# A change to a kernel

A Trainium2 kernel in raw Bass. Each change is traced through the code before it is run; then its result is given, and at the end why.

## The inputs

From the reference program:

~~~python
D_MODEL = 1024
BATCH = 1
SEQ = 512
DEPTH = 1
D_MIX = D_MODEL
D_A = D_MIX // 2
D_B = D_MIX - D_A
CHUNK = 128
H_A = 4
HD_A = D_A // H_A
H_B = 4
HD_B = D_B // H_B
CONV_W = 31
D_FF = 4 * D_MODEL
IN_COLS = 2 * D_A + 2 * D_B
EPS = 1e-6
HEAD_DIM = 64
DSA_HEADS = 8
DIFF_HEADS = 4
DIFF_DIM = 64
IDX_HEADS = 8
IDX_DIM = 64
TOPK_MAX = 256
D_FF_2 = 4 * D_MODEL
ROPE_THETA = 10000.0
Q_BLOCK = 128
NEG = -1e30
DSA_W = DSA_HEADS * HEAD_DIM
DIFF_W = DIFF_HEADS * 2 * DIFF_DIM
MIX_W = DSA_W + DIFF_W
IN_SIZES = (DSA_W, DSA_W, DSA_W,
            IDX_HEADS * IDX_DIM, IDX_DIM, IDX_HEADS,
            DIFF_W, DIFF_W, DIFF_W)
IN_COLS_2 = int(sum(IN_SIZES))
SPLIT_POINTS = tuple(int(v) for v in np.cumsum(IN_SIZES)[:-1])
f32 = jnp.float32
_drawn_inputs = setup_inputs
def setup_inputs(seed=0):
    out = dict(first_inputs(seed))
    for name, value in second_inputs(seed + 1).items():
        if name != "x":
            out[name + "_2"] = value
    return out
def setup_inputs(seed=0):
    import zlib
    import numpy as np
    out = dict(_drawn_inputs(seed))
    spreads = {}
    factors = {'sgu_ln_g': 9.54,
     'sgu_ln_b': 23.607,
     'conv_ln_b': 3.391,
     'g_post_mix_2': 3.989,
     'g_pre_mlp_2': 12.617,
     'g_post_mlp_2': 45.136,
     'g_diff_sub_2': 12.129,
     'lambda_q1_2': 43.528,
     'lambda_k1_2': 200.0,
     'lambda_q2_2': 2.781,
     'sgu_b': 3.059}
    for name, (base, spread) in spreads.items():
        noise = np.random.default_rng([zlib.crc32(name.encode()), seed]).standard_normal(out[name].shape)
        drawn = base * np.exp(spread * noise) if base else spread * noise
        out[name] = __import__('jax').numpy.asarray(drawn.astype(out[name].dtype))
    for name, factor in factors.items():
        out[name] = (out[name] * factor).astype(out[name].dtype)
    return out
~~~

## The kernel

This version passes the check below. Parts that the changes do not touch are left out, as marked.

~~~python
from contextlib import ExitStack
import math
import numpy as np
import concourse.bass as bass
from concourse import mybir
F32 = mybir.dt.float32
F32R = mybir.dt.float32r
ALU = mybir.AluOpType
ACT = mybir.ActivationFunctionType
P = 128
D = 1024
S = 512
KT = D // P
TB = S // P
FF = 4 * D
FT = FF // P
FH = FT // 2
TAPS = 31
PAD = TAPS - 1
HEADS = 8
HD = 64
TOPK = 128
DIFF_HEADS = 4
EPS = 1e-6
NEG = -1e30
TAKEN = -3e38
LAM_INIT = 0.8 - 0.6 * math.exp(0.0)
IDX_SCALE = (8 ** -0.5) * (64 ** -0.5)
ATT_SCALE = 64 ** -0.5
SLOTS = 4
POOL_TILES = 2
C_GLU = 0
C_V = C_GLU + 8
C_U = C_V + 4
C_OUT1 = C_U + 4
C_FF1 = C_OUT1 + 8
C_IDXK = C_FF1 + 4 * FH
C_QI = C_IDXK + 1
C_QD = C_QI + 4
C_KD = C_QD + 4
C_VD = C_KD + 4
C_VA = C_VD + 4
C_QA = C_VA + 4
C_KA = C_QA + 4
C_OUT2 = C_KA + 4
C_FF2 = C_OUT2 + 8
CHUNKS = C_FF2 + 4 * FH
E_V, E_U, E_OUT1 = 8, 12, 16
E_FF1 = E_OUT1 + 16
E_P2 = E_FF1 + 2 * FH
E_VD = E_P2 + 13
E_VA = E_VD + 4
E_QA = E_VA + 4
E_OUT2 = E_QA + 8
E_FF2 = E_OUT2 + 8
DIFF_TILES = DIFF_HEADS * TB
TILES = DIFF_TILES + HEADS * TB
STEPS_AFTER = (2, 1, 2, 1, 2, 1, 1, 1)
def tile_of(n):
    if n < DIFF_TILES:
        return True, n // TB, n % TB
    return False, (n - DIFF_TILES) // TB, n % TB
def score_tile(n):
    return 2 * n if n < DIFF_TILES else DIFF_TILES + n
COLS = {}
# ... lines 66 to 71 left out
NCOLS = _at
ROW_LNG, ROW_LNB, ROW_BS, ROW_LAM = 0, S, 2 * S, 3 * S
NROWS = 3 * S + 4 * HD
def build(nc, a):
    ctx = ExitStack()
    with ctx:
        place = [nc.sbuf_base + (-nc.sbuf_base) % 64]
        def size(shape):
            return 4 * int(np.prod(shape[1:]))
        def at(name, shape, dt, offset):
            return nc.alloc_sbuf_tensor_at(name, shape, dt, offset=offset)
        def sb(name, shape, dt=F32):
            offset = place[0]
            place[0] += size(shape) + (-size(shape)) % 32
            return at(name, shape, dt, offset)
        def sem(name):
            return ctx.enter_context(nc.semaphore(name))
# ... lines 89 to 92 left out
        wh = [sb(f"wh{i}", [P, 1024], F32R) for i in range(SLOTS)]
        wl = [sb(f"wl{i}", [P, 1024], F32R) for i in range(SLOTS)]
        uh_at = place[0]
        uh = sb("uh", [P, FH, S], F32R)
        ul_at = place[0]
        ul = sb("ul", [P, FH, S], F32R)
# ... lines 99 to 114 left out
        tmb = [sb(f"tmb{i}", [P, S]) for i in range(4)]
# ... lines 116 to 126 left out
        vg = at("vg", [P, TB, 512], F32, uh_at + half + 8192)
# ... lines 128 to 131 left out
        rows = at("rows", [P, NROWS], F32, behind)
        gpad = at("gpad", [P, 4, PAD + S], F32, behind + 7296)
# ... lines 134 to 155 left out
        bank = [ctx.enter_context(nc.psum_tensor(f"bank{i}", [P, S], F32)) for i in range(8)]
        NB = bank[7]
# ... lines 158 to 160 left out
        raw_loaded = [sem(f"raw_loaded{i}") for i in range(SLOTS)]
        high_ready, split_ready, chunk_done = sem("high_ready"), sem("split_ready"), sem("chunk_done")
        slot_open = sem("slot_open")
        consts_ready, sguw_masked = sem("consts_ready"), sem("sguw_masked")
        sums_done, sd_ready, diag_ready, bc_done, bc_used = (
            sem("sums_done"), sem("sd_ready"), sem("diag_ready"), sem("bc_done"), sem("bc_used"))
        xh_ready, xl_ready, sq_ready, sq_added = sem("xh_ready"), sem("xl_ready"), sem("sq_ready"), sem("sq_added")
        evacuated, down_out = sem("evacuated"), sem("down_out")
        dve_chain = sem("dve_chain")
        sig_ready, glu_ready, conv_step = sem("sig_ready"), sem("glu_ready"), sem("conv_step")
        centered, cm_ready, head_sq, silu_ready = (
            sem("centered"), sem("cm_ready"), sem("head_sq"), sem("silu_ready"))
        u_ready, v_stats, v_std, v_factor, v_normed, v_done = (
            sem("u_ready"), sem("v_stats"), sem("v_std"), sem("v_factor"), sem("v_normed"), sem("v_done"))
        mixed, mix_used = sem("mixed"), sem("mix_used")
        mixa_high, mixa_low, mixb_high, mixb_low = (
            sem("mixa_high"), sem("mixa_low"), sem("mixb_high"), sem("mixb_low"))
        square_ready, uh_ready, ul_ready = sem("square_ready"), sem("uh_ready"), sem("ul_ready")
        natural_done = sem("natural_done")
        gain_ready, second_mean, lam_dots, x3_ready = (
            sem("gain_ready"), sem("second_mean"), sem("lam_dots"), sem("x3_ready"))
        tables_scaled, rope_step, rope_ready = sem("tables_scaled"), sem("rope_step"), sem("rope_ready")
        rope_moved = [sem("rope_moved_even"), sem("rope_moved_odd")]
        ki_ready, ki_moved, wi_transposed, wnat_ready = (
            sem("ki_ready"), sem("ki_moved"), sem("wi_transposed"), sem("wnat_ready"))
        logit_done, relu_out, score_step, top_step = (
# ... lines 187 to 193 left out
        def col(name, k, n=1):
            return cols[:, COLS[name] + k:COLS[name] + k + n]
        block = ctx.enter_context(nc.Block())
        @block.sync
        def _(sp):
            stream = a["wstream"]
            for k in range(KT):
                for c in {0: (0,), 1: (1,), 7: (2,)}.get(k, ()):
                    sp.dma_start(raw[c][:], stream[c]).then_inc(raw_loaded[c], 16)
                sp.dma_start(x[:, k], a["xT"][k]).then_inc(x_loaded[k], 16)
            sp.dma_start(raw[3][:], stream[3]).then_inc(raw_loaded[3], 16)
            with sp.Fori(1, CHUNKS // SLOTS) as i:
                for c in range(SLOTS):
                    sp.wait_ge(split_ready, i * SLOTS + (c - SLOTS + 1))
                    sp.dma_start(raw[c][:], stream[bass.ds(i * SLOTS + c, 1), :, :].rearrange("a p n -> (a p) n")
                                 ).then_inc(raw_loaded[c], 16)
            for n in range(CHUNKS // SLOTS * SLOTS, CHUNKS):
                sp.wait_ge(split_ready, n - SLOTS + 1)
                sp.dma_start(raw[n % SLOTS][:], stream[n]).then_inc(raw_loaded[n % SLOTS], 16)
            vector_tiles = KT - POOL_TILES
            for k in range(vector_tiles):
# ... lines 215 to 222 left out
        def _(pool):
            nc.gpsimd.memset(ident[:], 0.0).then_inc(consts_ready, 1)
            nc.gpsimd.memset(mask[:], 0.0).then_inc(consts_ready, 1)
            nc.gpsimd.memset(center[:], -1.0 / P).then_inc(consts_ready, 1)
            pool.wait_ge(consts_ready, 3)
            nc.gpsimd.affine_select(out=ident[:], in_=ident[:], compare_op=ALU.not_equal, fill=1.0, base=0,
                                    pattern=[[-1, P]], channel_multiplier=1).then_inc(consts_ready, 1)
            nc.gpsimd.affine_select(out=center[:], in_=center[:], compare_op=ALU.not_equal, fill=1.0 - 1.0 / P,
                                    base=0, pattern=[[-1, P]], channel_multiplier=1).then_inc(consts_ready, 1)
            nc.gpsimd.affine_select(out=mask[:, S - P:], in_=mask[:, S - P:], compare_op=ALU.is_ge, fill=NEG,
                                    base=0, pattern=[[-1, P]], channel_multiplier=1).then_inc(consts_ready, 1)
            nc.gpsimd.memset(ones[:], 1.0).then_inc(consts_ready, 1)
            nc.gpsimd.memset(inv[:, 0:1], 1.0 / D).then_inc(consts_ready, 1)
            nc.gpsimd.memset(inv[:, 1:2], 1.0 / P).then_inc(consts_ready, 1)
            nc.gpsimd.memset(eps[:], EPS).then_inc(consts_ready, 1)
            nc.gpsimd.memset(gpad[:, :, 0:PAD], 0.0).then_inc(consts_ready, 1)
            def high(c):
                nc.gpsimd.tensor_scalar(wh[c][:], raw[c][:], 1.0, 1.0, ALU.mult, ALU.mult).then_inc(high_ready, 1)
            def low(c):
                nc.gpsimd.tensor_tensor(wl[c][:], raw[c][:], wh[c][:].bitcast(F32), ALU.subtract
                                        ).then_inc(split_ready, 1)
            for c in range(SLOTS):
                pool.wait_ge(raw_loaded[c], 16)
                high(c)
                pool.wait_ge(high_ready, c + 1)
                low(c)
            pool.wait_ge(sguw_loaded, 16)
            nc.gpsimd.affine_select(out=sguw[:], in_=sguw[:], compare_op=ALU.is_ge, fill=0.0, base=0,
                                    pattern=[[0, 4], [1, P]], channel_multiplier=-1).then_inc(sguw_masked, 1)
            def split_rounds(first, last):
                with pool.Fori(first, last) as i:
                    for c in range(SLOTS):
                        pool.wait_ge(raw_loaded[c], i * 16 + 16)
                        pool.wait_ge(chunk_done, i * SLOTS + (c - SLOTS + 1))
                        pool.sem_inc(slot_open, 1)
                        high(c)
                        pool.wait_ge(high_ready, i * SLOTS + (c + 1))
                        low(c)
            split_rounds(1, C_FF2 // SLOTS + 1)
            pool.wait_ge(bc_used, 13)
            pool.wait_ge(evacuated, E_FF2)
            pool.wait_ge(y_scaled, 1)
            for k in range(1, KT):
                nc.gpsimd.tensor_tensor(y[:, k], y[:, k], rb[:], ALU.mult).then_inc(y_scaled, 1)
            split_rounds(C_FF2 // SLOTS + 1, CHUNKS // SLOTS)
            for n in range(CHUNKS // SLOTS * SLOTS, CHUNKS):
                pool.wait_ge(raw_loaded[n % SLOTS], 16 * (n // SLOTS + 1))
                pool.wait_ge(chunk_done, n - SLOTS + 1)
                high(n % SLOTS)
                pool.wait_ge(high_ready, n + 1)
                low(n % SLOTS)
            pool.wait_ge(bc_used, 15)
            for j in range(POOL_TILES):
                k = KT - POOL_TILES + j
                nc.gpsimd.tensor_tensor(y[:, k], y[:, k], rb[:], ALU.mult).then_inc(pool_result, 1)
                pool.wait_ge(pool_result, 2 * j + 1)
                nc.gpsimd.tensor_tensor(x[:, k], x[:, k], y[:, k], ALU.add).then_inc(pool_result, 1)
        @block.tensor
        def _(pe):
            mm = nc.tensor.matmul
            def three(out, wh_, wl_, mh, ml, start, stop):
                mm(out, wh_, mh, start=start, stop=False)
                mm(out, wh_, ml, start=False, stop=False)
                return mm(out, wl_, mh, start=False, stop=stop)
            def chunk_transposed(s, out, mh, ml, operand=None, tiles0=0, start=True, stop=True, halfway=None):
                for k in range(8):
                    if operand is not None:
                        pe.wait_ge(operand[0], operand[1] + k + 1)
                    ks = slice(k * P, k * P + P)
                    last = three(out, wh[s][:, ks], wl[s][:, ks], mh[:, tiles0 + k], ml[:, tiles0 + k],
                                 start and k == 0, stop and k == 7)
                    if k == 3 and halfway is not None:
                        halfway()
                last.then_inc(chunk_done, 1)
            def group_natural(n0, b0, before, between=()):
                for j in range(4):
                    s = (n0 + j) % SLOTS
                    pe.wait_ge(split_ready, n0 + j + 1)
                    for t in range(TB):
# ... lines 302 to 311 left out
                        if j == 3 and t < 3:
                            last.then_inc(natural_done, 1)
                    last.then_inc(chunk_done, 1)
                    for stage in between[j:j + 1]:
                        stage()
# ... lines 317 to 331 left out
            def norm_sums(i, src, which, ready, count, src2=None):
                if i >= 1:
                    pe.wait_ge(bc_used, i)
                pe.wait_ge(ready, count)
                for t in range(TB):
                    last = mm(NB[:, t:t + 1], src[:, t * P:t * P + P], inv[:, which:which + 1], start=True, stop=True)
                if src2 is not None:
                    for t in range(TB):
                        last = mm(NB[:, 4 + t:5 + t], src2[:, t * P:t * P + P], inv[:, which:which + 1],
                                  start=True, stop=True)
                last.then_inc(sums_done, 1)
            def norm_spread(i):
                pe.wait_ge(diag_ready, i + 1)
                mm(NB[:], ones[:], diag[:].rearrange("p a b -> p (a b)"), start=True, stop=True).then_inc(bc_done, 1)
            def conv_center(h):
                if h:
                    pe.wait_ge(cm_ready, h)
                pe.wait_ge(conv_step, (h + 1) * TAPS)
                mm(bank[4][:], center[:], conv_a[:, h % 2], start=True, stop=False)
                mm(bank[4][:], center[:], conv_o[:, h % 2], start=False, stop=True).then_inc(centered, 1)
            def mix_tokens(h):
                if h == 0:
                    pe.wait_ge(sguw_masked, 1)
                    pe.wait_ge(v_done, TB)
                if h >= 2:
                    pe.wait_ge(mix_used, h - 1)
                out = bank[5 + h % 2]
                for c in range(TB):
                    mm(out[:, c * P:c * P + P], vg[:, c, h * P:h * P + P], sguw[:, h], start=True, stop=False)
                    last = mm(out[:, c * P:c * P + P], ones[0:1, :], rows[0:1, ROW_BS + h * P:ROW_BS + h * P + P],
                              start=False, stop=True)
                last.then_inc(mixed, 1)
            pe.wait_ge(consts_ready, 11)
            several(C_GLU, (0, 1), (xl_ready, 0), 7, lambda: norm_sums(0, ss, 0, sq_added, KT))
# ... lines 366 to 382 left out
                if m == 1:
                    norm_spread(2)
                if m == 2:
                    pe.wait_ge(rows_loaded, 16)
                    mix_tokens(0)
                    mix_tokens(1)
            mix_tokens(2)
            mix_tokens(3)
            def out1(side, m, ks):
                n = C_OUT1 + 4 * side + m
                pe.wait_ge(split_ready, n + 1)
                for o in range(2):
                    used = E_OUT1 + 8 * side + 2 * m + o
                    if ks[0] == 0:
                        pe.wait_ge(evacuated, used - 3)
                    for k in ks:
                        pe.wait_ge((mixa_low, mixb_low)[side], k + 1)
                        ws = slice(k * 256 + o * P, k * 256 + o * P + P)
                        last = three(bank[used % 4][:], wh[n % SLOTS][:, ws], wl[n % SLOTS][:, ws],
                                     uh[:, 4 * side + k], ul[:, 4 * side + k], k == 0, k == 3)
                if ks[-1] == 3:
                    last.then_inc(chunk_done, 1)
            for m in range(4):
                out1(0, m, range(4))
                if m == 0:
                    conv_center(2)
                if m == 1:
                    norm_sums(3, sq[0], 1, head_sq, 3)
                if m == 2:
                    norm_spread(3)
            conv_center(3)
            out1(1, 0, range(3))
            norm_sums(4, sq[1], 1, head_sq, 4)
            out1(1, 1, range(3))
            norm_spread(4)
            for m in range(2):
                out1(1, m, range(3, 4))
            for m in range(2, 4):
                out1(1, m, range(4))
            def feed_forward(c0, e0, down0, xl0, ul0, i, squares, together):
                for h in range(2):
                    up0 = c0 + 2 * FH * h
                    first = 0
                    if h == 0:
                        first = 1
                        if together:
                            several(up0, (0, 1, 2), (xl_ready, xl0), 7, lambda: norm_sums(i, ss, 0, sq_added, squares),
                                    evacuated_before=e0 - 4)
                        for c in range(3 if together else 0, 4):
                            pe.wait_ge(split_ready, up0 + c + 1)
                            pe.wait_ge(evacuated, e0 + c - 3)
                            chunk_transposed((up0 + c) % SLOTS, bank[c][:], xh, xl,
                                             operand=(xl_ready, xl0) if c == 0 else None,
                                             halfway=(lambda: norm_spread(i)) if together else None)
                            if c == 0:
                                norm_sums(i, ss, 0, sq_added, squares)
                            if c == 1:
                                norm_spread(i)
                    with pe.Fori(first, FH // 4) as r:
                        for c in range(4):
                            pe.wait_ge(split_ready, r * 4 + (up0 + c + 1))
                            pe.wait_ge(evacuated, r * 4 + (e0 + h * FH + c - 3))
                            chunk_transposed((up0 + c) % SLOTS, bank[c][:], xh, xl)
                    dn0 = up0 + FH
                    for c in range(4):
                        o, kk = divmod(c, 2)
                        pe.wait_ge(split_ready, dn0 + c + 1)
                        if kk == 0 and down0 + 8 * h:
                            pe.wait_ge(down_out, down0 + 8 * h + o - 1)
                        chunk_transposed((dn0 + c) % SLOTS, bank[4 + o][:], uh, ul, tiles0=8 * kk,
                                         operand=(ul_ready, ul0 + h * FH + 8 * kk) if o == 0 else None,
                                         start=kk == 0, stop=kk == 1)
                    with pe.Fori(1, 4) as r:
                        for c in range(4):
                            o, kk = divmod(c, 2)
                            pe.wait_ge(split_ready, r * 4 + (dn0 + c + 1))
                            if kk == 0:
                                pe.wait_ge(down_out, r * 2 + (down0 + 8 * h + o - 1))
                            chunk_transposed((dn0 + c) % SLOTS, bank[4 + o][:], uh, ul, tiles0=8 * kk,
                                             start=kk == 0, stop=kk == 1)
            feed_forward(C_FF1, E_FF1, 0, KT, 0, 5, 2 * KT, False)
            def project(n, u, operand=None):
                pe.wait_ge(split_ready, n + 1)
                pe.wait_ge(evacuated, E_P2 + u - 3)
                chunk_transposed(n % SLOTS, bank[u % 4][:], xh, xl, operand=operand)
            def logits(i0):
                for i in range(i0, i0 + 4):
                    tb, h = 1 + i // HEADS, i % HEADS
                    N = (tb + 1) * P
# ... lines 472 to 504 left out
            def scores(n):
                diff, h, tb = tile_of(n)
                N = (tb + 1) * P
# ... lines 508 to 522 left out
            def turn(n):
                diff, h, tb = tile_of(n)
                pe.wait_ge(probs_ready, n + 1)
                if n == DIFF_TILES:
                    pe.wait_ge(evacuated, E_OUT2)
                elif n:
                    pe.wait_ge(pT_ready, n if diff else n - 1)
                out = bank[3 if diff or n % 2 else 0]
                for j in range(tb + 1):
                    last = nc.tensor.transpose(out[:, j * P:j * P + P], probs[2 * (n % 3)][:, j * P:j * P + P], ident[:])
                last.then_inc(turned, 1)
# ... lines 534 to 597 left out
            for t in range(TB):
                ts = slice(t * P, t * P + P)
                mm(NB[:, t:t + 1], ss[:, ts], inv[:, 0:1], start=True, stop=False)
                last = mm(NB[:, t:t + 1], sq[1][:, ts], inv[:, 0:1], start=False, stop=True)
            last.then_inc(sums_done, 1)
            norm_spread(14)
        @block.scalar
        def _(act):
            A = nc.scalar.activation
            act.dma_start(cols[:], a["cols"]).then_inc(cols_loaded, 16)
            def norm_sd(i):
                act.wait_ge(sums_done, i + 1 if i < 7 else i)
                A(sd[:, 0:TB], NB[:, 0:TB], ACT.Sqrt, bias=eps[:]).then_inc(sd_ready, 1)
            def norm_rb(i, out, first=None):
                act.wait_ge(bc_done, i + 1)
                if first is not None:
                    act.wait_ge(*first)
                A(out[:], NB[:], ACT.Copy).then_inc(bc_used, 1)
            squares = [0]
            def square(src, scale=1.0):
                i = squares[0]
                if i >= 2:
                    act.wait_ge(sq_added, i - 1)
                A(sq[i % 2][:], src, ACT.Square, scale=scale).then_inc(sq_ready, 1)
                squares[0] += 1
# ... lines 623 to 628 left out
            act.dma_start(sguw[:], a["sguw"]).then_inc(sguw_loaded, 16)
            act.dma_start(rows[:], a["rows"].partition_broadcast(P)).then_inc(rows_loaded, 16)
            norm_sd(0)
            norm_rb(0, rb)
            def sigmoid(j):
                act.wait_ge(evacuated, 2 * j + 2)
                A(tmb[j][:], tmp[j][:], ACT.Sigmoid).then_inc(sig_ready, 1)
            def head_in(h):
                act.wait_ge(centered, h + 1)
                if h >= 2:
                    act.wait_ge(bc_used, h)
                    act.wait_ge(sums_done, h)
                A(cm[:, h % 2], bank[4][:], ACT.Copy).then_inc(cm_ready, 1)
                act.wait_ge(cm_ready, h + 1)
                if h < 2:
                    act.wait_ge(sq_added, KT)
                A(sq[h % 2][:], cm[:, h % 2], ACT.Square).then_inc(head_sq, 1)
            def head_out(h):
                act.wait_ge(bc_used, h + 2)
                if h >= 2:
                    act.wait_ge(mixb_low, h - 1)
                A(tmb[2 + h % 2][:], tmp[2 + h % 2][:], ACT.Silu, scale=col("conv_g", h), bias=col("conv_lb", h)
                  ).then_inc(silu_ready, 1)
                act.wait_ge(silu_ready, h + 1)
                A(uh[:, 4 + h], tmb[2 + h % 2][:], ACT.Copy).then_inc(mixb_high, 1)
            def u_gelu(j):
                act.wait_ge(evacuated, E_U + j + 1)
                A(ug[:, j], tmp[j % 2][:], ACT.Gelu).then_inc(u_ready, 1)
            def v_gelu(t):
                if t < 3:
                    act.wait_ge(natural_done, t + 1)
                else:
                    act.wait_ge(chunk_done, C_V + 4)
                A(vg[:, t], bank[t][:], ACT.Gelu, scale=rn1[:, t:t + 1]).then_inc(evacuated, 1)
            def a_high(h):
                act.wait_ge(mix_used, h + 1)
                A(uh[:, h], tmb[h % 2][:], ACT.Copy).then_inc(mixa_high, 1)
            sigmoid(0)
            sigmoid(1)
# ... lines 668 to 672 left out
            for t in range(TB):
                v_gelu(t)
            act.wait_ge(v_stats, TB)
            A(mvs[:, :, 2:3], mvs[:, :, 1:2], ACT.Sqrt, bias=eps[:]).then_inc(v_std, 1)
            head_in(1)
            norm_sd(2)
            act.wait_ge(v_factor, 1)
            for t in range(TB):
                A(vg[:, t], vg[:, t], ACT.Identity, scale=mvs[:, t, 3:4], bias=mvs[:, t, 4:5]).then_inc(v_normed, 1)
            u_gelu(0)
            u_gelu(1)
# ... lines 684 to 696 left out
            for k in range(KT):
                act.wait_ge(evacuated, E_OUT1 + 8 + k + 1)
                A(xh[:, k], x[:, k], ACT.Copy, scale=col("norm2", k)).then_inc(xh_ready, 1)
                if k == 0:
# ... lines 701 to 706 left out
            def hidden(e0, u0):
                for h in range(2):
                    with act.Fori(0, FH // 4) as r:
                        for c in range(4):
                            act.wait_ge(evacuated, r * 4 + (e0 + h * FH + c + 1))
                            if u0 or h:
                                act.wait_ge(ul_ready, r * 4 + (u0 + h * FH + c - 3))
                            A(tmb[c][:], tmp[c][:], ACT.Square).then_inc(square_ready, 1)
                            A(uh[:, bass.ds(r * 4 + c, 1), :].rearrange("p a n -> p (a n)"), tmp[c][:], ACT.Square
                              ).then_inc(uh_ready, 1)
# ... lines 717 to 730 left out
            def move_rope(g, dst, m):
                act.wait_ge(rope_ready, g + 1)
                for hh in range(4):
                    for part in range(2):
                        p0 = 64 * (hh % 2) + 32 * part
                        act.dma_start(dst[p0:p0 + 32, 2 * m + hh // 2], ropey[32 * hh:32 * hh + 32, g % 2, part]
                                      ).then_inc(rope_moved[g % 2], 16)
# ... lines 738 to 745 left out
            def relu(i0):
                for i in range(i0, i0 + 4):
                    N = (2 + i // HEADS) * P
                    act.wait_ge(logit_done, i + 1)
                    if i >= 4:
                        act.wait_ge(score_step, i - 3)
                    else:
                        act.wait_ge(sq_added, 4 * KT)
                    A(relus[i % 4][:, 0:N], bank[4 + i % 4][:, 0:N], ACT.Relu).then_inc(relu_out, 1)
            def natural(dst, n0, before):
                for t in range(TB):
                    if t < 3:
                        act.wait_ge(natural_done, before + t + 1)
                    else:
                        act.wait_ge(chunk_done, n0 + 4)
                    A(dst[:, t], bank[(1 + t) % 4][:], ACT.Copy, scale=rn1[:, t:t + 1]).then_inc(evacuated, 1)
# ... lines 762 to 773 left out
            def exp(n):
                diff, h, tb = tile_of(n)
                N = (tb + 1) * P
                for e in range(2 if diff else 1):
                    slot = 2 * (n % 3) + e
                    act.wait_ge(shifted, score_tile(n) + e + 1)
                    A(probs[slot][:, 0:N], probs[slot][:, 0:N], ACT.Exp, scale=-1.0, bias=soft[:, slot:slot + 1],
                      accum_out=soft[:, 8 + slot:9 + slot]).then_inc(exp_done, 1)
            def keep_turned(n):
                diff, h, tb = tile_of(n)
                N = (tb + 1) * P
                act.wait_ge(turned, n + 1)
                if n >= 2:
                    act.wait_ge(pv_done, n - 1)
                else:
                    act.wait_ge(score_step, 24)
                A(pT[n % 2][:, 0:N], bank[3 if diff or n % 2 else 0][:, 0:N], ACT.Copy).then_inc(pT_ready, 1)
            def keep_output(h):
                act.wait_ge(pv_done, 4 * (h + 1))
                if h == 0:
                    act.wait_ge(ki_moved, 64)
                    act.wait_ge(rope_ready, 6)
                if h >= 2:
                    act.wait_ge(sums_done, 6 + h)
                A(kept[h][:], bank[6][:], ACT.Copy).then_inc(o_kept, 1)
                act.wait_ge(o_kept, h + 1)
                A(sq[h % 2][:], kept[h][:], ACT.Square).then_inc(head_sq, 1)
# ... lines 801 to 859 left out
        def _(dve):
            V = nc.vector
            chain = [0]
            def link(ins):
                chain[0] += 1
                ins.then_inc(dve_chain, 1)
                dve.wait_ge(dve_chain, chain[0])
            def mul(out, p, q):
                return V.tensor_tensor(out, p, q, ALU.mult)
            squares = [0]
            lows = [0]
            def add_square(acc, first):
                i = squares[0]
                dve.wait_ge(sq_ready, i + 1)
                if first:
                    V.tensor_copy(acc[:], sq[i % 2][:]).then_inc(sq_added, 1)
                else:
                    dve.wait_ge(sq_added, i)
                    V.tensor_tensor(acc[:], acc[:], sq[i % 2][:], ALU.add).then_inc(sq_added, 1)
                squares[0] += 1
            def low_part(k, src, gain):
                dve.wait_ge(xh_ready, lows[0] + 1)
                V.scalar_tensor_tensor(out=xl[:, k], in0=src, scalar=gain, in1=xh[:, k].bitcast(F32),
                                       op0=ALU.mult, op1=ALU.subtract).then_inc(xl_ready, 1)
                lows[0] += 1
            def low_of(k, src):
                dve.wait_ge(xh_ready, lows[0] + 1)
                V.tensor_tensor(xl[:, k], src, xh[:, k].bitcast(F32), ALU.subtract).then_inc(xl_ready, 1)
                lows[0] += 1
            def spread(i, r):
                if i:
                    dve.wait_ge(bc_done, i)
                V.tensor_tensor(diag[:], ident[:].unsqueeze(1).to_broadcast([P, TB, P]),
                                r.unsqueeze(2).to_broadcast([P, TB, P]), ALU.mult).then_inc(diag_ready, 1)
            def norm_diag(i, keep=None):
                dve.wait_ge(sd_ready, i + 1)
                if i:
                    dve.wait_ge(diag_ready, i)
                link(V.reciprocal(rn[:, 0:TB], sd[:, 0:TB]))
                if keep is not None:
                    link(V.tensor_copy(keep[:], rn[:, 0:TB]))
                spread(i, rn[:, 0:TB])
# ... lines 902 to 908 left out
            def value(j):
                dve.wait_ge(chunk_done, C_GLU + 2 * j + 1)
                mul(gpad[:, j, PAD:], bank[(2 * j) % 4][:], rb[:]).then_inc(evacuated, 1)
            def gate(j):
                dve.wait_ge(chunk_done, C_GLU + 2 * j + 2)
                mul(tmp[j][:], bank[(2 * j + 1) % 4][:], rb[:]).then_inc(evacuated, 1)
            def glu(j):
                dve.wait_ge(sig_ready, j + 1)
                mul(gpad[:, j, PAD:], gpad[:, j, PAD:], tmb[j][:]).then_inc(glu_ready, 1)
            steps = [0]
            def conv(taps):
                for i in range(steps[0], steps[0] + taps):
                    j, t = divmod(i, TAPS)
                    if t == 0:
                        dve.wait_ge(glu_ready, j + 1)
                        if j >= 2:
                            dve.wait_ge(centered, j - 1)
                    acc = (conv_o if t % 2 else conv_a)[:, j % 2]
                    src = gpad[:, j, t:t + S]
                    w = col("conv_w", j * TAPS + t)
                    if t == 0:
                        ins = V.tensor_scalar(acc, src, w, col("conv_b", j), ALU.mult, ALU.add)
                    elif t == 1:
                        ins = V.tensor_scalar(acc, src, w, None, ALU.mult)
                    else:
                        dve.wait_ge(conv_step, i - 1)
                        ins = V.scalar_tensor_tensor(out=acc, in0=src, scalar=w, in1=acc, op0=ALU.mult, op1=ALU.add)
                    ins.then_inc(conv_step, 1)
                steps[0] += taps
            def u_scale(j):
                dve.wait_ge(chunk_done, C_U + j + 1)
                dve.wait_ge(evacuated, E_U)
                if j >= 2:
                    dve.wait_ge(u_ready, j - 1)
                else:
                    dve.wait_ge(sig_ready, 4)
                mul(tmp[j % 2][:], bank[j % 4][:], rb[:]).then_inc(evacuated, 1)
            def head_scale(h):
                dve.wait_ge(bc_done, h + 2)
                if h >= 2:
                    dve.wait_ge(silu_ready, h - 1)
                mul(tmp[2 + h % 2][:], cm[:, h % 2], NB[:]).then_inc(bc_used, 1)
            def head_low(h):
                dve.wait_ge(mixb_high, h + 1)
                V.tensor_tensor(ul[:, 4 + h], tmb[2 + h % 2][:], uh[:, 4 + h].bitcast(F32), ALU.subtract
                                ).then_inc(mixb_low, 1)
            def v_moments(t):
                dve.wait_ge(evacuated, E_V + t + 1)
                link(V.bn_stats(stats[:, t, 0:6], vg[:, t]))
                V.bn_aggr(mvs[:, t, 0:2], stats[:, t, 0:6]).then_inc(v_stats, 1)
            def v_factors():
                dve.wait_ge(v_std, 1)
                link(V.reciprocal(mvs[:, :, 3:4], mvs[:, :, 2:3]))
                link(mul(mvs[:, :, 5:6], mvs[:, :, 0:1], mvs[:, :, 3:4]))
                V.tensor_scalar(mvs[:, :, 4:5], mvs[:, :, 5:6], -1.0, None, ALU.mult).then_inc(v_factor, 1)
            def v_gain(t):
                dve.wait_ge(v_normed, t + 1)
                link(mul(vg[:, t], vg[:, t], rows[:, ROW_LNG:ROW_LNG + S]))
                V.tensor_tensor(vg[:, t], vg[:, t], rows[:, ROW_LNB:ROW_LNB + S], ALU.add).then_inc(v_done, 1)
            def gated(h):
                dve.wait_ge(mixed, h + 1)
                dve.wait_ge(u_ready, h + 1)
                if h >= 2:
                    dve.wait_ge(mixa_low, h - 1)
                mul(tmb[h % 2][:], bank[5 + h % 2][:], ug[:, h]).then_inc(mix_used, 1)
            def gated_low(h):
                dve.wait_ge(mixa_high, h + 1)
                V.tensor_tensor(ul[:, h], tmb[h % 2][:], uh[:, h].bitcast(F32), ALU.subtract).then_inc(mixa_low, 1)
            def out1(k, side):
                dve.wait_ge(chunk_done, C_OUT1 + 4 * side + k // 2 + 1)
                if side:
                    dve.wait_ge(evacuated, E_OUT1 + KT)
                V.tensor_tensor(x[:, k], bank[k % 4][:], x[:, k], ALU.add).then_inc(evacuated, 1)
            value(0)
            gate(0)
            glu(0)
            conv(5)
            value(1)
            conv(8)
            gate(1)
            conv(2)
            glu(1)
            conv(6)
            value(2)
            conv(8)
            gate(2)
            conv(2)
            glu(2)
            conv(6)
            value(3)
            conv(8)
            gate(3)
            conv(2)
            glu(3)
            norm_diag(1)
            conv(7)
            head_scale(0)
            conv(2)
            head_low(0)
            conv(14)
            dve.wait_ge(rows_loaded, 16)
            for t in range(TB):
                v_moments(t)
            conv(3)
            v_factors()
            norm_diag(2)
            for t in range(TB):
                v_gain(t)
            u_scale(0)
            conv(4)
            u_scale(1)
            head_scale(1)
            conv(8)
            u_scale(2)
            head_low(1)
            gated(0)
            gated(1)
            conv(3)
            gated_low(0)
            gated_low(1)
            u_scale(3)
            conv(1)
            gated(2)
            gated(3)
            conv(1)
            gated_low(2)
            gated_low(3)
            rest = 4 * TAPS - steps[0]
            conv(rest - 20)
            out1(0, 0)
            out1(1, 0)
            norm_diag(3)
            conv(8)
            out1(2, 0)
            out1(3, 0)
            head_scale(2)
            conv(8)
            out1(4, 0)
            out1(5, 0)
            head_low(2)
            conv(4)
            out1(6, 0)
            out1(7, 0)
            norm_diag(4)
            head_scale(3)
            head_low(3)
            for k in range(0, KT, 2):
                for j in (k, k + 1):
                    out1(j, 1)
                for j in (k, k + 1):
                    low_part(j, x[:, j], col("norm2", j))
                    add_square(ss, j == 0)
            norm_diag(5)
            dve.wait_ge(bc_used, 6)
            def hidden(h, e0, u0, up0):
                with dve.Fori(0, FH // 4) as r:
                    for c in range(4):
                        dve.wait_ge(chunk_done, r * 4 + (up0 + c + 1))
                        if u0 or h:
                            dve.wait_ge(uh_ready, r * 4 + (u0 + h * FH + c - 3))
                        V.scalar_tensor_tensor(out=tmp[c][:], in0=bank[c][:], scalar=0.0, in1=rb[:], op0=ALU.max,
                                               op1=ALU.mult).then_inc(evacuated, 1)
                        dve.wait_ge(uh_ready, r * 4 + (u0 + h * FH + c + 1))
                        V.tensor_tensor(ul[:, bass.ds(r * 4 + c, 1), :].rearrange("p a n -> p (a n)"), tmb[c][:],
                                        uh[:, bass.ds(r * 4 + c, 1), :].rearrange("p a n -> p (a n)").bitcast(F32),
                                        ALU.subtract).then_inc(ul_ready, 1)
            def down_loop(dn0, acc, add, done0):
                with dve.Fori(0, 4) as r:
                    for o in range(2):
                        dve.wait_ge(chunk_done, r * 4 + (dn0 + 2 * o + 2))
                        dst = acc[:, bass.ds(r * 2 + o, 1), :].rearrange("p a n -> p (a n)")
                        if add:
                            V.tensor_tensor(dst, bank[4 + o][:], dst, ALU.add).then_inc(down_out, 1)
                        else:
                            V.tensor_copy(dst, bank[4 + o][:]).then_inc(down_out, 1)
            def down_tile(k, dn0, acc, done0):
                dve.wait_ge(chunk_done, dn0 + 2 * k + 2)
                dve.wait_ge(down_out, done0)
                V.tensor_tensor(acc[:, k], bank[4 + k % 2][:], acc[:, k], ALU.add).then_inc(down_out, 1)
            hidden(0, E_FF1, 0, C_FF1)
            down_loop(C_FF1 + FH, x, True, 0)
            hidden(1, E_FF1, 0, C_FF1 + 2 * FH)
            link(V.tensor_scalar(diff_gain[:], col("diff_g", 0), 1.0 - LAM_INIT, None, ALU.mult))
            mul(fgp[:], col("final", 0, 8), col("pre_mix", 0, 8)).then_inc(gain_ready, 1)
            dve.wait_ge(gain_ready, 1)
            for k in range(KT):
# ... lines 1095 to 1133 left out
            def rope_first(g, n, first):
                dve.wait_ge(chunk_done, n + 1)
                if g:
                    dve.wait_ge(rope_ready, g)
                else:
                    dve.wait_ge(ki_ready, 1)
                mul(tmp[0][:], first[:], cosr[:]).then_inc(rope_step, 1)
                mul(tmb[3][:], first[:], sinr[:]).then_inc(evacuated, 1)
            def rope_second(g, n, second):
                dve.wait_ge(chunk_done, n + 2)
                mul(tmp[1][:], second[:], sinr[:]).then_inc(rope_step, 1)
                mul(tmp[2][:], second[:], cosr[:]).then_inc(evacuated, 1)
            def rope_join(g, out0):
                if g >= 2:
                    dve.wait_ge(rope_moved[g % 2], 128 * (g // 2))
                dve.wait_ge(rope_step, 3 * g + 2)
                V.tensor_tensor(ropey[:, g % 2, 0], tmp[0][:], tmp[1][:], ALU.subtract).then_inc(rope_step, 1)
                dve.wait_ge(evacuated, out0 + 2)
                dve.wait_ge(rope_step, 3 * g + 3)
                V.tensor_tensor(ropey[:, g % 2, 1], tmp[2][:], tmb[3][:], ALU.add).then_inc(rope_ready, 1)
            def early_rope(g):
                rope_first(g, C_QI + 2 * g, bank[(2 * g + 1) % 4])
                rope_second(g, C_QI + 2 * g, bank[(2 * g + 2) % 4])
                rope_join(g, E_P2 + 1 + 2 * g)
            def index_scores(i0):
                for i in range(i0, i0 + 4):
                    tb, h = 1 + i // HEADS, i % HEADS
                    N = (tb + 1) * P
# ... lines 1162 to 1175 left out
            def top(rounds):
                for _ in range(rounds):
                    for q in range(3):
                        N = (q + 2) * P
# ... lines 1180 to 1182 left out
                    for q in range(3):
                        N = (q + 2) * P
# ... lines 1185 to 1210 left out
            def shift(n):
                diff, h, tb = tile_of(n)
                N = (tb + 1) * P
# ... lines 1214 to 1223 left out
            def normalise(n):
                diff, h, tb = tile_of(n)
                N = (tb + 1) * P
# ... lines 1227 to 1264 left out
            for c, steps in enumerate(STEPS_AFTER):
# ... lines 1266 to 1278 left out
                if c == 6:
                    dve.wait_ge(top_step, marks[0])
                    for tb in range(1, TB):
                        N = (tb + 1) * P
# ... lines 1283 to 1323 left out
def kernel(**inputs):
# ... lines 1325 to 1328 left out
    def columns(v):
        return np.reshape(v, (-1, P)).T
    def tiles(w, n):
        k, m = w.shape
        return w.reshape(k // P, P, m // n, n).transpose(2, 1, 0, 3).reshape(m // n, P, -1)
    def natural(w):
        return w.reshape(4, 2, P, 512).transpose(0, 2, 1, 3).reshape(4, P, 1024)
    def halves(w):
        return w.reshape(D, 2, 4, 2, 32).transpose(0, 1, 3, 2, 4).reshape(D, 512)
    def down(w):
        return w.reshape(2, 2, 8, P, 8, P).transpose(0, 4, 1, 3, 2, 5).reshape(2, 16, P, 1024)
    def feed_forward(w_up, w_down):
        up, dn = tiles(w_up, P).reshape(2, FH, P, 1024), down(w_down)
        return [up[0], dn[0], up[1], dn[1]]
    w_in, w_out = f["w_in"][0], f["w_out"][0]
    u, v, val, gate = (w_in[:, 512 * i:512 * i + 512] for i in range(4))
    glu = np.stack([tiles(val, P), tiles(gate, P)], axis=1).reshape(8, P, 1024)
# ... lines 1346 to 1357 left out
    rows = [f["sgu_ln_g"], f["sgu_ln_b"], f["sgu_b"], f["lambda_q1_2"], f["lambda_k1_2"], f["lambda_q2_2"],
            f["lambda_k2_2"]]
    freq = (f32(1.0) / np.power(f32(10000.0), np.arange(0, HD, 2, dtype=f32) / f32(HD))).astype(f32)
    angle = (np.arange(S, dtype=f32)[:, None] * freq[None, :]).T
    arrays = {
# ... lines 1363 to 1367 left out
        "cos": np.tile(np.cos(angle), (4, 1)),
        "sin": np.tile(np.sin(angle), (4, 1)),
# ... lines 1370 to 1373 left out
    a = {n: nc.dram_tensor(n, v.shape, mybir.dt.from_np(v.dtype), kind="ExternalInput").ap()
         for n, v in arrays.items()}
    a["out"] = nc.dram_tensor("out", (KT, P, S), F32, kind="ExternalOutput").ap()
# ... lines 1377 to 1380 left out
~~~

## The check

Each version is built for the chip and then run in the instruction-level simulator with its race detector on. The run must end, and the outputs must be finite and agree with the reference within bounds. A version can fail by a data race, a semaphore race, a deadlock, NaN or inf, wrong values, a read of memory that it has not written, or a refusal by the build. The simulator fills memory that was never written with NaN and refuses most reads of bytes that still belong to an earlier tile. The race detector takes semaphore waits and drains, with what follows from them, as order. Queue order serves between TensorE's matmuls and transposes, except in the row-tile case below; on another engine it does not order a compute instruction's write after an earlier compute instruction's read, whatever the distance. It also counts as data races, when nothing orders them, two engines on one PSUM bank and 32-partition quadrant, reads included; two matmuls from different row tiles of one tiling mode into one bank and quadrant; and two Pool instructions in which different Q7 cores both read or both write the same 16 partitions, the cores being counted from each operand's start partition. A wait on an engine's compute instruction covers its earlier compute instructions. Most reads of SBUF or PSUM bytes last written under another tensor's name are refused, padding included.

## Change 1, to the kernel above

~~~diff
--- before.py
+++ after.py
@@ -170,8 +170,9 @@
         sig_ready, glu_ready, conv_step = sem("sig_ready"), sem("glu_ready"), sem("conv_step")
         centered, cm_ready, head_sq, silu_ready = (
             sem("centered"), sem("cm_ready"), sem("head_sq"), sem("silu_ready"))
-        u_ready, v_stats, v_std, v_factor, v_normed, v_done = (
-            sem("u_ready"), sem("v_stats"), sem("v_std"), sem("v_factor"), sem("v_normed"), sem("v_done"))
+        u_ready, v_stats, v_std, v_factor, v_normed, v_gained, v_done = (
+            sem("u_ready"), sem("v_stats"), sem("v_std"), sem("v_factor"), sem("v_normed"),
+            sem("v_gained"), sem("v_done"))
         mixed, mix_used = sem("mixed"), sem("mix_used")
         mixa_high, mixa_low, mixb_high, mixb_low = (
             sem("mixa_high"), sem("mixa_low"), sem("mixb_high"), sem("mixb_low"))
@@ -258,7 +259,33 @@
                         high(c)
                         pool.wait_ge(high_ready, i * SLOTS + (c + 1))
                         low(c)
-            split_rounds(1, C_FF2 // SLOTS + 1)
+            def split_chunk(n):
+                pool.wait_ge(raw_loaded[n % SLOTS], 16 * (n // SLOTS + 1))
+                pool.wait_ge(chunk_done, n - SLOTS + 1)
+                high(n % SLOTS)
+                pool.wait_ge(high_ready, n + 1)
+                low(n % SLOTS)
+            def glu(j):
+                pool.wait_ge(sig_ready, j + 1)
+                pool.wait_ge(glu_ready, j)
+                nc.gpsimd.tensor_tensor(gpad[:, j, PAD:], gpad[:, j, PAD:], tmb[j][:], ALU.mult).then_inc(glu_ready, 1)
+            def head_low(h):
+                pool.wait_ge(mixb_high, h + 1)
+                nc.gpsimd.tensor_tensor(ul[:, 4 + h], tmb[2 + h % 2][:], uh[:, 4 + h].bitcast(F32), ALU.subtract
+                                        ).then_inc(mixb_low, 1)
+            def v_shift():
+                for t in range(TB):
+                    pool.wait_ge(v_gained, t + 1)
+                    nc.gpsimd.tensor_tensor(vg[:, t], vg[:, t], rows[:, ROW_LNB:ROW_LNB + S], ALU.add
+                                            ).then_inc(v_done, 1)
+            after_chunk = {C_GLU + 7: lambda: glu(1), C_V + 1: lambda: glu(2), C_U: lambda: glu(3),
+                           C_U + 2: lambda: head_low(0), C_OUT1 + 1: v_shift, C_OUT1 + 3: lambda: head_low(1),
+                           C_OUT1 + 7: lambda: head_low(2)}
+            for n in range(SLOTS, C_FF1):
+                split_chunk(n)
+                if n in after_chunk:
+                    after_chunk[n]()
+            split_rounds(C_FF1 // SLOTS, C_FF2 // SLOTS + 1)
             pool.wait_ge(bc_used, 13)
             pool.wait_ge(evacuated, E_FF2)
             pool.wait_ge(y_scaled, 1)
@@ -266,11 +293,7 @@
                 nc.gpsimd.tensor_tensor(y[:, k], y[:, k], rb[:], ALU.mult).then_inc(y_scaled, 1)
             split_rounds(C_FF2 // SLOTS + 1, CHUNKS // SLOTS)
             for n in range(CHUNKS // SLOTS * SLOTS, CHUNKS):
-                pool.wait_ge(raw_loaded[n % SLOTS], 16 * (n // SLOTS + 1))
-                pool.wait_ge(chunk_done, n - SLOTS + 1)
-                high(n % SLOTS)
-                pool.wait_ge(high_ready, n + 1)
-                low(n % SLOTS)
+                split_chunk(n)
             pool.wait_ge(bc_used, 15)
             for j in range(POOL_TILES):
                 k = KT - POOL_TILES + j
@@ -392,13 +415,16 @@
                 n = C_OUT1 + 4 * side + m
                 pe.wait_ge(split_ready, n + 1)
                 for o in range(2):
-                    used = E_OUT1 + 8 * side + 2 * m + o
-                    if ks[0] == 0:
-                        pe.wait_ge(evacuated, used - 3)
+                    out = 2 * m + o
+                    b = (0, 1, 2, 3, 5, 6, 2, 3)[out] if side else out % 4
+                    if ks[0] == 0 and side and m == 2:
+                        pe.wait_ge(mix_used, 4)
+                    elif ks[0] == 0:
+                        pe.wait_ge(evacuated, E_OUT1 + (out + 5 if side else out - 3))
                     for k in ks:
                         pe.wait_ge((mixa_low, mixb_low)[side], k + 1)
                         ws = slice(k * 256 + o * P, k * 256 + o * P + P)
-                        last = three(bank[used % 4][:], wh[n % SLOTS][:, ws], wl[n % SLOTS][:, ws],
+                        last = three(bank[b][:], wh[n % SLOTS][:, ws], wl[n % SLOTS][:, ws],
                                      uh[:, 4 * side + k], ul[:, 4 * side + k], k == 0, k == 3)
                 if ks[-1] == 3:
                     last.then_inc(chunk_done, 1)
@@ -415,10 +441,10 @@
             norm_sums(4, sq[1], 1, head_sq, 4)
             out1(1, 1, range(3))
             norm_spread(4)
-            for m in range(2):
+            out1(1, 2, range(3))
+            for m in range(3):
                 out1(1, m, range(3, 4))
-            for m in range(2, 4):
-                out1(1, m, range(4))
+            out1(1, 3, range(4))
             def feed_forward(c0, e0, down0, xl0, ul0, i, squares, together):
                 for h in range(2):
                     up0 = c0 + 2 * FH * h
@@ -647,6 +673,8 @@
                 act.wait_ge(bc_used, h + 2)
                 if h >= 2:
                     act.wait_ge(mixb_low, h - 1)
+                else:
+                    act.wait_ge(glu_ready, h + 3)
                 A(tmb[2 + h % 2][:], tmp[2 + h % 2][:], ACT.Silu, scale=col("conv_g", h), bias=col("conv_lb", h)
                   ).then_inc(silu_ready, 1)
                 act.wait_ge(silu_ready, h + 1)
@@ -950,6 +978,7 @@
                 mul(tmp[2 + h % 2][:], cm[:, h % 2], NB[:]).then_inc(bc_used, 1)
             def head_low(h):
                 dve.wait_ge(mixb_high, h + 1)
+                dve.wait_ge(mixb_low, h)
                 V.tensor_tensor(ul[:, 4 + h], tmb[2 + h % 2][:], uh[:, 4 + h].bitcast(F32), ALU.subtract
                                 ).then_inc(mixb_low, 1)
             def v_moments(t):
@@ -963,8 +992,7 @@
                 V.tensor_scalar(mvs[:, :, 4:5], mvs[:, :, 5:6], -1.0, None, ALU.mult).then_inc(v_factor, 1)
             def v_gain(t):
                 dve.wait_ge(v_normed, t + 1)
-                link(mul(vg[:, t], vg[:, t], rows[:, ROW_LNG:ROW_LNG + S]))
-                V.tensor_tensor(vg[:, t], vg[:, t], rows[:, ROW_LNB:ROW_LNB + S], ALU.add).then_inc(v_done, 1)
+                mul(vg[:, t], vg[:, t], rows[:, ROW_LNG:ROW_LNG + S]).then_inc(v_gained, 1)
             def gated(h):
                 dve.wait_ge(mixed, h + 1)
                 dve.wait_ge(u_ready, h + 1)
@@ -978,7 +1006,8 @@
                 dve.wait_ge(chunk_done, C_OUT1 + 4 * side + k // 2 + 1)
                 if side:
                     dve.wait_ge(evacuated, E_OUT1 + KT)
-                V.tensor_tensor(x[:, k], bank[k % 4][:], x[:, k], ALU.add).then_inc(evacuated, 1)
+                b = (0, 1, 2, 3, 5, 6, 2, 3)[k] if side else k % 4
+                V.tensor_tensor(x[:, k], bank[b][:], x[:, k], ALU.add).then_inc(evacuated, 1)
             value(0)
             gate(0)
             glu(0)
@@ -987,24 +1016,20 @@
             conv(8)
             gate(1)
             conv(2)
-            glu(1)
             conv(6)
             value(2)
             conv(8)
             gate(2)
             conv(2)
-            glu(2)
             conv(6)
             value(3)
             conv(8)
             gate(3)
             conv(2)
-            glu(3)
             norm_diag(1)
             conv(7)
             head_scale(0)
             conv(2)
-            head_low(0)
             conv(14)
             dve.wait_ge(rows_loaded, 16)
             for t in range(TB):
@@ -1020,7 +1045,6 @@
             head_scale(1)
             conv(8)
             u_scale(2)
-            head_low(1)
             gated(0)
             gated(1)
             conv(3)
@@ -1045,7 +1069,6 @@
             conv(8)
             out1(4, 0)
             out1(5, 0)
-            head_low(2)
             conv(4)
             out1(6, 0)
             out1(7, 0)
~~~

### Trace

1. Hunks in order.
 - New semaphore `v_gained`.
 - Pool: rounds 1 to 5 unrolled into `split_chunk(4..23)`, without `sem_inc(slot_open, 1)`. `glu(1..3)`, `head_low(0..2)` and `v_shift` run after chunks 7, 9, 12, 14, 19, 23 and 17. The dynamic rounds now start at 6.
 - Pool tail: calls `split_chunk`.
 - PE `out1`: side 1 uses banks 0,1,2,3,5,6,2,3 with new waits. Its third chunk also runs `range(3)` first.
 - ACT `head_out`: waits `glu_ready >= h + 3` for h < 2.
 - DVE: `head_low` waits `mixb_low`. `v_gain` loses its link and its add. `out1` uses the same bank table. `glu(1..3)` and `head_low(0..2)` are removed.

2. Constants: C_V=8, C_U=12, C_OUT1=16, C_FF1=24, C_FF2=125; E_U=12, E_OUT1=16, E_FF1=32. `range(4, 24)` followed by rounds 6 to 31 covers every chunk once. For n=4, `raw_loaded[0] >= 32` and `chunk_done >= 1` match the old round 1, c=0. For n=23 the waits are `raw_loaded[3] >= 96` and `chunk_done >= 20`. `high_ready` and `split_ready` still rise once per chunk, so round 6 resumes at `high_ready >= 25`. No printed line waits on `slot_open`, so its lower count meets nothing visible.

3. Does `glu(1)` on Pool read finished data? `sig_ready >= 2` follows ACT's `evacuated >= 4`, which covers DVE's `value(1)` (third) and `gate(1)` (fourth). Both `gpad[:, 1, PAD:]` and `tmb[1]` are therefore written. For j=2 the same chain uses evacuated 6, for j=3 it uses 8. DVE's conv at i=31, 62 and 93 waits `glu_ready >= 2, 3, 4`. DVE's first increment is followed by `pool.wait_ge(glu_ready, 1)`, so the increments are ordered.

4. Can the moved gates deadlock? Chunk 7 needs `chunk_done >= 4` and DVE reaches `gate(1)` after 13 taps, with no need of `glu(1)`. DVE taps run 5, 13, 15, 21, 29, 31, and only tap index 31 needs `glu_ready >= 2`; `gate(2)` comes before it. Index 62 lies inside `conv(14)` (56 to 70) and needs `glu(2)`, which stands after chunk 9 (`chunk_done >= 6`). Index 93 lies in `conv(14)` (90 to 104) and needs `glu(3)`, after chunk 12 (`chunk_done >= 9`). Each depends only on earlier work.

5. Who protects `tmb` from being overwritten? `head_out(0)` writes `tmb[2]`, which Pool's `glu(2)` reads; `act.wait_ge(glu_ready, 3)` orders it. `head_out(1)` and `tmb[3]` use 4. DVE's `gated(1)` writes `tmb[1]` long after DVE waited `glu_ready >= 2`. `head_out(2)` waits `mixb_low >= 1` before reusing `tmb[2]`, which now means Pool's `head_low(0)`.

6. The removed DVE gates carried `sig_ready >= 3` and `>= 4`. Can `head_scale(0)` overwrite `tmp[2]` while ACT's `sigmoid(2)` reads it? Its printed chain is `bc_done >= 2`, from `norm_spread(1)`, from `norm_diag(1)`, from ACT's `norm_sd(1)`. ACT's order of `sigmoid(2)` and `norm_sd(1)` lies in left-out lines. With `sigmoid(2)` first, the wait covers the earlier ACT instruction; no printed line shows the reverse. `head_scale(1)` follows `norm_sd(2)`, printed after those lines, so `tmp[3]` is covered once `sigmoid(3)` is among them. The old code forced that, since DVE's old `glu(3)` preceded `v_moments`, which ACT's `wait_ge(v_stats, TB)` needs. `u_scale(0)` keeps its own `sig_ready >= 4`.

7. Where does `head_out(0)` stand on ACT? The old DVE `head_low(0)` preceded `v_moments`, so `head_out(0)` precedes ACT's `v_stats` wait, hence sits before the `v_gelu` loop. Its new wait needs Pool's `glu(2)`, after chunk 9, which needs no V output. Pool's `head_low(0)`, after chunk 14, needs `chunk_done >= 11`, then `mixb_high >= 1`. Chunks 8 to 14 are already split by then, so PE can finish V and start U. No cycle.

8. `v_shift`: Pool waits `v_gained >= t + 1`, raised by DVE's in-place product. DVE waited `rows_loaded` before `v_moments`, so Pool's read of `rows` is ordered through that semaphore. Chunk 17 needs `chunk_done >= 14`, PE's chunk 13. `mix_tokens(0)` stands at m == 2, whose chunk 14 is already split and whose predecessor is chunk 13. DVE's `v_gain` precedes `u_scale(0)` and `gated(0)`, so it does not wait on mixing. PE's `v_done >= 4` counts Pool's four adds. Dropping the `link` keeps `dve_chain` consistent, because `chain[0]` counts calls.

9. `head_low(1)` after chunk 19 needs `chunk_done >= 16`, then `mixb_high >= 2`. The old DVE order put that before `gated(0)`, so `head_out(1)` does not depend on mixing. `head_low(2)` after chunk 23 needs `chunk_done >= 20`, the end of side 0, then `head_out(2)` via `head_scale(2)`. DVE places `head_scale(2)` after `out1(3, 0)`. PE's side 1 waits `mixb_low >= 3` with chunks 20 to 23 already split. DVE's `head_low(3)` waits `mixb_low >= 3`, so the fourth increment follows Pool's three.

10. Removed DVE waits on `mixb_high`: the next writers of `tmp[2]` and `tmp[3]` are `head_scale(2)` and `(3)`, and `dve.wait_ge(silu_ready, h - 1)` still orders them after ACT's read.

11. Side 1 banks, by hand.
 - out 0 and 1: banks 0 and 1, `evacuated >= 21` and 22, exactly side 0's tiles 4 and 5.
 - out 2 and 3: banks 2 and 3, 23 and 24, tiles 6 and 7.
 - out 4 and 5: banks 5 and 6, `mix_used >= 4`, so `gated(2)` and `gated(3)` have read them.
 - out 6: bank 2, 16+11=27, DVE's side 1 tile 2.
 - out 7: bank 3, 28, tile 3.
 DVE's table agrees with PE's.

12. Do the split groups damage one another? Open groups sit in banks 0, 1, 2, 3, 5, 6; the norm uses bank 7 and centering bank 4. The Trainium skill's PSUM page limits a start flag's clearing to its own bank, so resuming at k=3 adds properly. `chunk_done` rises in order for 20, 21, 22, 23.

13. Do later users of the banks wait enough? Feed-forward c=0 waits 29, c=2 waits 31 and c=3 waits 32; bank 2's last reader raises 31 and bank 3's raises 32. The first down matmul into bank 5 has no `down_out` wait, yet PE already passed `evacuated >= 29`, raised by DVE's read of bank 5.

14. Pool legality: all new operands are SBUF tiles of 128 partitions, so none touches PSUM and core k serves the same partitions each time. The F32R output of `ul` resembles `low`'s `wl`. `wh` reuse: Pool's earlier `low` read is ordered by PE's wait on `split_ready` and then `chunk_done`. Hidden Square writes to `tmb[2]` follow `evacuated`, which follows PE's use of `mixb_low`.

15. Weighing: no fault follows from the printed lines. The riskiest new access is Pool's read of `tmb[2]` in `glu(2)` against `head_out(0)`, closed by `act.wait_ge(glu_ready, h + 3)`. What remains open is the unseen ACT order behind `tmp[2]` and an unseen waiter on `slot_open`. The forecast is a pass.

Verdict before the run: it passes the check (chance of passing: 80 in 100).

### Result

The version passed the check.

## Why change 1 passed

A near version failed with a data race:

~~~text
PsumBankConflict: PSUM bank conflict (core 0): DVE READ(bank0) and the earlier PE WRITE(bank0) both use PSUM bank 0, partitions 0-31, and nothing orders them: the earlier instruction is PE instruction #656 and engine DVE is only synchronized with PE instructions through #641.
Prior Instruction I-1304 :  PE Matmult out=[dt.float32@bank0_set:[[512, 128], [1, 512]]] in=[dt.float32r@xh_50_set+2048:[[4096, 128], [1, 512]], dt.float32r@wl0_60_set+512:[[1024, 128], [1, 128]]] start_tensor_calc=False stop_tensor_calc=False tile_size=(128, 128) tile_position=(0, 0) 
[cut]
~~~

From that version to this one:

~~~diff
--- before.py
+++ after.py
@@ -417,9 +417,9 @@
                 for o in range(2):
                     out = 2 * m + o
-                    b = (0, 1, 2, 3, 5, 6, 0, 1)[out] if side else out % 4
+                    b = (0, 1, 2, 3, 5, 6, 2, 3)[out] if side else out % 4
                     if ks[0] == 0 and side and m == 2:
                         pe.wait_ge(mix_used, 4)
                     elif ks[0] == 0:
-                        pe.wait_ge(evacuated, E_OUT1 + (out - 3 if not side else out + 5 if m < 2 else out + 3))
+                        pe.wait_ge(evacuated, E_OUT1 + (out + 5 if side else out - 3))
                     for k in ks:
                         pe.wait_ge((mixa_low, mixb_low)[side], k + 1)
@@ -1007,5 +1007,5 @@
                 if side:
                     dve.wait_ge(evacuated, E_OUT1 + KT)
-                b = (0, 1, 2, 3, 5, 6, 0, 1)[k] if side else k % 4
+                b = (0, 1, 2, 3, 5, 6, 2, 3)[k] if side else k % 4
                 V.tensor_tensor(x[:, k], bank[b][:], x[:, k], ALU.add).then_inc(evacuated, 1)
             value(0)
~~~

One place to break it was the hand-over of the side 1 banks to the feed-forward. PE's first four feed-forward chunks write banks 0 to 3, one bank each, after `pe.wait_ge(evacuated, e0 + c - 3)`, which is 29, 30, 31 and 32 with E_FF1 = 32. Within banks 0 to 3, those counts allow tile 6 only in bank 2 or 3 and tile 7 only in bank 3. The table `(0, 1, 2, 3, 5, 6, 2, 3)` puts them there. Banks 0 and 1 are read last at 25 and 26, bank 2 by tile 6 at 31, and bank 3 by tile 7 at 32.

The near version ended its table with `0, 1`. DVE's read of tile 6 from bank 0 then raised 31, while PE refilled bank 0 from 29 on, the count of tile 4 in bank 5. The message names a DVE read of bank0 and an earlier PE write from `xh` and `wl0`. That write is likely chunk C_FF1 (24, slot 0), and the read likely `out1(6, 1)`. Bank 1's `evacuated` wait fell short in the same way (30 against 32), but PE had by then waited `xl_ready >= 16` in chunk c=0, which DVE raises after its read of tile 7.

The wait for tiles 6 and 7 moved with the table: `out + 5` gives 27 and 28, the reads of tiles 2 and 3. The rule on one bank and quadrant comes from the check and the message, and the Trainium skill's PSUM page calls it a hardware error.

The trace in hindsight. The forecast was right. Step 13 decided it: it sets bank 2's last read at 31 and bank 3's at 32 against the feed-forward waits. It leaves out banks 0 and 1, whose last reads are at 25 and 26 against waits of 29 and 30. Step 15 named Pool's read of `tmb[2]` as riskiest, whereas the near failure was in the banks.

Step 2 is false in "covers every chunk once": `range(4, 24)` and rounds 6 to 31 cover chunks 4 to 127. Chunks 0 to 3 and 128 to 188 belong to other loops.

Steps 6, 7 and 8 rested partly on left-out ACT or PE lines. The pass settles, for the simulator, the doubts over `tmp[2]` and `slot_open`.

To carry over. When a change moves tiles to other PSUM banks, recount for each bank its last read against the wait of the next stage that writes that bank, even where that stage's own lines are unchanged.
